# A change to a kernel

A Trainium2 kernel in raw Bass. Each change is traced through the code before it is run; then its result is given, and at the end why.

## The inputs

From the reference program:

~~~python
D_MODEL = 1024
BATCH = 1
SEQ = 256
DEPTH = 4
DEC_BATCH = 8
DEC_SEQ = 8
PAST_LEN = 2048
PAGE_SIZE = 128
N_MIXERS = 3
LAYER_MIXER = tuple(i % N_MIXERS for i in range(DEPTH))
N_RWKV = LAYER_MIXER.count(0)
N_MLA = LAYER_MIXER.count(1)
N_GDN = LAYER_MIXER.count(2)
N_VRES = max(N_RWKV - 1, 0)
NORM_EPS = 1e-6
RW_N = 64
RW_H = D_MODEL // RW_N
RW_DECAY_LORA = 64
RW_A_LORA = 64
RW_V_LORA = 32
RW_G_LORA = 160
RW_LNX_EPS = 64e-5
MLA_H = 16
MLA_NOPE = 64
MLA_ROPE = 32
MLA_V = 64
MLA_Q_LORA = 512
MLA_KV_LORA = 256
MLA_SCALE = (MLA_NOPE + MLA_ROPE) ** -0.5
ROPE_THETA = 10000.0
Q_BLOCK = 128
GDN_QK_H = 8
GDN_V_H = 16
GDN_DK = 128
GDN_DV = 128
GDN_QK_DIM = GDN_QK_H * GDN_DK
GDN_V_DIM = GDN_V_H * GDN_DV
GDN_CONV_DIM = 2 * GDN_QK_DIM + GDN_V_DIM
GDN_IN = GDN_CONV_DIM + GDN_V_DIM + 2 * GDN_V_H
GDN_CONV = 4
GDN_CHUNK = 64
D_FF = 2816
FFN_CONV = 3
kernel_name = 'hybrid_rwkv7_mla_gdn_convffn_step'
~~~

The reference program's inputs, by name, type and shape:

~~~text
x_prompt: float32 [1, 256, 1024]
x_sample: float32 [8, 8, 1024]
state_rwkv_wkv: float32 [2, 8, 16, 64, 64]
state_rwkv_shift: float32 [2, 8, 1024]
cache_mla_latent: float32 [1, 160, 128, 256]
cache_mla_krope: float32 [1, 160, 128, 32]
state_gdn_S: float32 [1, 8, 16, 128, 128]
state_gdn_conv: float32 [1, 8, 3, 4096]
state_ffn_conv: float32 [4, 8, 2, 5632]
page_table: int32 [8, 16]
norm_w: float32 [4, 4, 1024]
rw_mu: float32 [2, 6, 1024]
rw_wrkv: float32 [2, 3, 1024, 1024]
rw_w0: float32 [2, 1024]
rw_w1: float32 [2, 1024, 64]
rw_w2: float32 [2, 64, 1024]
rw_a0: float32 [2, 1024]
rw_a1: float32 [2, 1024, 64]
rw_a2: float32 [2, 64, 1024]
rw_v0: float32 [1, 1024]
rw_v1: float32 [1, 1024, 32]
rw_v2: float32 [1, 32, 1024]
rw_g1: float32 [2, 1024, 160]
rw_g2: float32 [2, 160, 1024]
rw_kk: float32 [2, 1024]
rw_ka: float32 [2, 1024]
rw_rk: float32 [2, 16, 64]
rw_lnx_w: float32 [2, 1024]
rw_lnx_b: float32 [2, 1024]
rw_wo: float32 [2, 1024, 1024]
mla_w_in: float32 [1, 1024, 800]
mla_q_norm: float32 [1, 512]
mla_kv_norm: float32 [1, 256]
mla_w_qb: float32 [1, 512, 1536]
mla_w_uk: float32 [1, 256, 16, 64]
mla_w_uv: float32 [1, 256, 16, 64]
mla_wo: float32 [1, 1024, 1024]
gdn_w_in: float32 [1, 1024, 6176]
gdn_conv_w: float32 [1, 4, 4096]
gdn_a_log: float32 [1, 16]
gdn_dt_bias: float32 [1, 16]
gdn_norm_w: float32 [1, 128]
gdn_wo: float32 [1, 2048, 1024]
ffn_w_up: float32 [4, 1024, 5632]
ffn_conv_w: float32 [4, 3, 5632]
ffn_conv_b: float32 [4, 5632]
ffn_w_down: float32 [4, 2816, 1024]
~~~

## The kernel

This version passes the check below. Parts that the changes do not touch are left out, as marked.

~~~python
from contextlib import ExitStack
import numpy as np
import concourse.bass as bass
from concourse import mybir
F32 = mybir.dt.float32
I32 = mybir.dt.int32
ALU = mybir.AluOpType
ACT = mybir.ActivationFunctionType
AX = mybir.AxisListType
P = 128
D, SEQ, DEC, STEPS = 1024, 256, 8, 8
DEPTH, DFF = 4, 2816
# ... lines 13 to 28 left out
def constants():
# ... lines 30 to 42 left out
    for lev in range(6):
        w, row, col = 2 ** lev, i[:, None] % 64, np.arange(64)[None, :]
        if lev == 0:
            cols["hlev0"] = (row // 2 == col // 2) & (row % 2 == 0) & (col % 2 == 1)
# ... lines 47 to 72 left out
    for mla in (False, True):
        at, out, off = {}, [], 0
        for k, v in cols.items():
            if (k in ("swap", "spread", "group4", "causal", "causal8", "cos", "sin")) == mla:
                v = np.asarray(v, np.float32)
                at[k] = (off, v.shape[1])
                off += v.shape[1]
# ... lines 80 to 82 left out
CONST_AT, CONST, MLA_CONST_AT, MLA_CONST = constants()
# ... lines 84 to 92 left out
SHARED = {
# ... lines 94 to 97 left out
    "rwkv_inverse_products": "amm pmm imm invt_done",
# ... lines 99 to 130 left out
    "rwkv_chunk_sums": "am p inv y state m0 z sam m_new",
# ... lines 132 to 162 left out
    def to(self, name, step, n=1):
        sem = SEMAPHORE_OF.get(name, name)
        self.count[sem] = self.count.get(sem, 0) + n
        self.found[name, step] = self.count[sem]
        return self.sem(sem), n
    def at(self, name, step):
        return self.sem(SEMAPHORE_OF.get(name, name)), (self.values[name, step] if self.values else 1)
def build(nc, io, values, layers=DEPTH):
    ctx = ExitStack()
    with ctx:
        sig = Signals(nc, ctx, values)
        to, at = sig.to, sig.at
# ... lines 175 to 194 left out
        A = sb("arena", [P, AR])
        def const(name, a=0, b=None):
            off, n = CONST_AT[name]
            return C[:, off + a:off + (n if b is None else b)]
# ... lines 199 to 204 left out
        def arena(off, *dims):
            n = int(np.prod(dims))
            assert off + n <= AR, (off, n, AR)
            ap = A[:, off:off + n]
# ... lines 209 to 215 left out
        ident, ones, onesB = const("ident"), const("ones"), const("onesB")
# ... lines 217 to 225 left out
        def add_rows(key, parts, p0=0):
            i = len(plan)
            loads, off = [], 0
            for src in parts:
                r, n = src.shape
                loads.append((W[p0:p0 + r, i % NS, off:off + n], src))
                off += n
# ... lines 233 to 888 left out
        def act_loads(act):
            act.dma_start(C[:, 0:2 * P], io["const"][:, 0:2 * P]).then_inc(*to("const_in", 0, 16))
# ... lines 891 to 895 left out
            act.dma_start(C[:, 2 * P:NCONST], io["const"][:, 2 * P:NCONST]).then_inc(*to("const_rest", 0, 16))
# ... lines 897 to 1006 left out
        def unit(u):
            o = u0 + u * U
            return dict(am=arena(o, 4, 256), tv=arena(o + 1024, 4, 192), p=arena(o + 1792, 4, 64), off=arena(o + 2048, 4, 64),
# ... lines 1010 to 1238 left out
        def dve_rwkv(dve, l):
# ... lines 1240 to 1295 left out
            for m in range(MT):
                ins = dve.tensor_tensor_scan(block(B7)[:, m, :], const("seg64"), block(BR)[:, m, :], 0.0, ALU.mult, ALU.add)
# ... lines 1298 to 1303 left out
            for b in (B7, BR):
                part = block(b)[:, :, SEQ:NT].rearrange("p m (b s) -> p m b s", b=DEC)
                ins = dve.tensor_tensor(part, part, GE[:, :, 4:12].unsqueeze(3).broadcast_to([P, MT, DEC, 8]), ALU.subtract)
# ... lines 1307 to 1388 left out
            return (i, el * 64) if kind == "p" else (4 * i + el, SEQ)
        def levels(n):
            return range(6 if n < 8 else 3)
        def unit_of(n, l=0):
            return (UNIT if l in rw_of else GUNIT)[n % 4]
        def chunk_part(k):
            return divmod(k, 3)
        def unit_free(n, el):
            return ("ymm", (n - 4, el)) if 4 <= n < 10 else None
        def chunk_at(g, lev):
            return (lev if lev < 4 else None) if g == 0 else {2: 0, 3: 1, 5: 2}.get(lev) if g < 4 else None
        EA = [arena(u0 + 4 * U + 1024 * i, 4, P) for i in range(2)]
        ER = [arena(u0 + 4 * U + 1024 * i + 512, 4, P) for i in range(2)]
        def ea_er(s):
            base = u0 + 4 * U + 1024 * s
            return A[:, base:base + 1024].rearrange("p (x c h g t) -> p x c h g t", x=2, c=4, h=2, g=4)
        def ea_r(tile, t0):
            return A[:, BA * BLK:BA * BLK + 2 * BR * BLK].rearrange("p (x n) -> p x n", x=2)[:, :, tile * NT + t0:tile * NT + t0 + 64]
        def pe_pair_in(pe, l, j):
            pe.wait_ge(*at(f"sin{j}", (l, j)))
            ps = bank(pe, ("sin", l, j), ("m0", (l, j)))
            for g in range(4):
                ins = pe.transpose(ps[:, g * P:(g + 1) * P], SIN[j][:, g, :], ident)
            ins.then_inc(*to("sin_turned", (l, j)))
        def pe_pair_read(pe, l, j):
            ps = bank(pe, ("z", l, j), ("z", (l, j)))
            pe.wait_ge(*at("er", (l, j // 4)))
            pe.wait_ge(*at("m0", (l, j)))
            out = ps[:, 0:256].rearrange("p (x h g t) -> p x h g t", x=2, h=2, g=4)
            for g in range(4):
                ins = mm(pe, out[:, :, :, g, :], M0[j % 4][:, g * P:(g + 1) * P], ea_er(j // 4)[:, :, j % 4, :, g, :], True, True)
            ins.then_inc(*to("z_done", (l, j)))
        def pe_pair_out(pe, l, j):
            ps = bank(pe, ("sout", l, j), ("sout", (l, j)))
            pe.wait_ge(*at("m_new", (l, j)))
            for g in range(4):
                ins = pe.transpose(ps[:, g * P:(g + 1) * P], M0[j % 4][:, g * P:(g + 1) * P], ident)
            ins.then_inc(*to("sout_turned", (l, j)))
        def act_pair_out(act, l, j):
            act.wait_ge(*at("sout_turned", (l, j)))
            act.activation(SIN[j], of(("sout", l, j)).rearrange("p (g n) -> p g n", g=4), ACT.Copy).then_inc(*to("sout", (l, j)))
        def dve_pair_in(dve, l, j):
            dve.wait_ge(*at("sin_turned", (l, j)))
            dve.tensor_tensor(by_batch(M0[j % 4]), by_batch(of(("sin", l, j))),
                              GE[:, j, 4:12].unsqueeze(2).broadcast_to([P, DEC, 64]), ALU.mult).then_inc(*to("m0", (l, j)))
        def dve_pair_read(dve, l, j):
            dve.wait_ge(*at("z_done", (l, j)))
            dve.tensor_tensor(ZB[j % 2].rearrange("p u (a c) -> p (u a) c", c=16),
                              of(("z", l, j))[:, 0:256].rearrange("p (a c) -> p a c", c=16),
                              const("zmask").unsqueeze(1).broadcast_to([P, 16, 16]), ALU.mult).then_inc(*to("z", (l, j)))
        by_batch = lambda ap: ap.rearrange("p (b n) -> p b n", b=DEC)
        SIN = [by.rearrange("p (g n) -> p g n", g=4) for by in
               [SMALL[:, 96 + 512 * i:608 + 512 * i] for i in range(3)] + [h_flat[:, 2048:2560]]
               + [arena(BB * BLK + 4096 + 512 * i, 512) for i in range(4)]]
        M0 = [arena(BB * BLK + 512 * i, 512) for i in range(4)]
        VM = [arena(BB * BLK + 2048 + 512 * i, DEC, 64) for i in range(2)]
        SAM = [arena(BB * BLK + 3072 + 512 * i, DEC, 64) for i in range(2)]
        ZB = [halves[1][:, 512 + 256 * i:768 + 256 * i].rearrange("p (u n) -> p u n", u=2) for i in range(2)]
        PST = halves[1][:, 1024:1152].rearrange("p (u n) -> p u n", u=2)
        def group(g):
            return 2 * g, 2 * g + 1
        def group_steps(g, lev):
            if g == 0:
                return [], []
# ... lines 1453 to 1463 stand in the diff
            def by_half(dst, src):
                return pool.tensor_tensor(dst.rearrange("p c (h t) -> p c h t", h=2),
                                          src.unsqueeze(2).broadcast_to([P, src.shape[1], 2, 64]),
                                          half.unsqueeze(1).unsqueeze(3).broadcast_to([P, src.shape[1], 2, 64]), ALU.mult)
            def sample_ends(s):
                by_half(EA[s], block(BA)[:, 4 * s:4 * s + 4, SEQ:NT])
                by_half(ER[s], block(BR)[:, 4 * s:4 * s + 4, SEQ:NT]).then_inc(*to("er", (l, s)))
            def values(j):
                pool.wait_ge(*at("tv", (l, 8 + j // 4, j % 4)))
                if j >= 2:
                    pool.wait_ge(*at("smm", (l, j - 2)))
# ... lines 1475 to 1482 stand in the diff
                values(j)
        def sp_rwkv_states(sp, l):
            ri = rw_of[l]
            quarters = [(c, side) for c in range(2) for side in range(2)]
            def rows(ap, j, c, side):
                return ap[ri][c::2, 2 * j + side].rearrange("g v k -> v g k")
            def tile(j, c, side):
                return SIN[j][64 * c:64 * c + 64, :, 64 * side:64 * side + 64]
            def load(j):
                for q in quarters:
                    sp.dma_start(tile(j, *q), rows(io["state_rwkv_wkv"], j, *q)).then_inc(*to(f"sin{j}", (l, j), 16))
            sp.wait_ge(*at("lora2_done", (l, "g", 7)))
            if ri:
                sp.wait_ge(*at("lora2_done", (l, "v", 7)))
            for j in range(3):
                load(j)
            sp.wait_ge(*at("bonus_summed", (l, 7)))
            load(3)
            if ri == 0:
                sp.wait_ge(*at("v_first_stored", 0))
            sp.wait_ge(*at("amm", (l, 9, 3)))
            for j in range(4, 8):
                load(j)
            for j in range(8):
                sp.wait_ge(*at("sout", (l, j)))
                for q in quarters:
                    sp.dma_start(rows(io["s_rwkv_wkv"], j, *q), tile(j, *q)).then_inc(*to("sout_stored", (l, j), 16))
        def pe_chunk_in(pe, l, n, el):
            tile, t0 = columns(*batch(n), el)
            b, k, v = [block(i)[:, tile, t0:t0 + 64] for i in (BB, BK, BV)]
            ps = bank(pe, ("tv", l, n, el), ("tv", (l, n, el)))
            for x, m in enumerate((v, b, k)):
                for hs in sides:
                    ins = turn_half(pe, ps[hs, x * 64:(x + 1) * 64], m[hs], hs)
                    if x == 2:
                        ins.then_inc(*to("tv_done", (l, n, el)))
            ps = bank(pe, ("am", l, n, el), ("am", (l, n, el)))
            for x, m in enumerate((b, k)):
                for hs in sides:
                    ins = mm(pe, ps[hs, x * P:(x + 1) * P].rearrange("p (y t) -> p y t", y=2), m[hs], ea_r(tile, t0)[hs], True, True)
                    if x == 1:
                        ins.then_inc(*to("amm", (l, n, el)))
        def pe_level_product(pe, l, n, lev):
            un = unit_of(n, l)
            if lev:
                pe.wait_ge(*at("inv", (l, n, lev - 1)))
            else:
                pe.wait_ge(*at("off", (l, n, 0)))
            if lev > 1:
                ps = bank(pe, ("invt", l, n, lev - 1), ("invt", (l, n, lev - 1)))
                for el in range(4):
                    for hs in sides:
                        ins = turn_half(pe, ps[hs, el * 64:el * 64 + 64], un["inv"][hs, el, 0:64], hs)
                        if el == 3:
                            ins.then_inc(*to("invt_done", (l, n, lev - 1)))
            ps = bank(pe, ("p", l, n, lev), ("p", (l, n, lev)) if lev else ("inv", (l, n, 0)))
            for el in range(4):
                for hs in sides:
                    out, off = ps[hs, el * 64:el * 64 + 64], (un["am"][hs, el, 0:64] if lev else un["off"][hs, el, :])
                    if lev:
                        ins = mm(pe, out, off, un["inv"][hs, el, 0:64], True, True)
                    else:
                        ins = turn_half(pe, out, off, hs)
                    if el == 3:
                        ins.then_inc(*to("pmm", (l, n, lev)))
# ... lines 1548 to 1560 left out
        def pe_chunk_step(pe, l, j, k):
# ... lines 1562 to 1564 left out
            if part == 0:
# ... lines 1566 to 1573 left out
                for hs in sides:
                    mm(pe, ps[hs, 0:64], un["am"][hs, c, P:192], un["tv"][hs, c, 0:64], not c, True)\
# ... lines 1576 to 1581 left out
            else:
# ... lines 1583 to 1586 left out
                for hs in sides:
                    mm(pe, out[hs, 0:64], un["tv"][hs, c, 0:64], un["am"][hs, c, 192:256], not c, False)
# ... lines 1589 to 1594 left out
                for hs in sides:
                    mm(pe, out[hs, 0:64], SAB[hs, u, :], un["am"][hs, c, 64:P], False, True).then_inc(*to("ymm", (l, j, c)))
# ... lines 1597 to 1601 left out
        def pe_rwkv_chunks(pe, l):
            pe.wait_ge(*at("prepared", (l, 7)))
            for el in range(4):
                for n in group(0):
                    pe_chunk_in(pe, l, n, el)
            for g in range(5):
                for lev in levels(2 * g):
                    first, second = group_steps(g, lev)
                    for n in group(g):
# ... lines 1611 to 1613 left out
                    if chunk_at(g, lev) is not None:
                        for n in group(g + 1):
# ... lines 1616 to 1618 left out
                    if lev:
                        for n in group(g):
# ... lines 1621 to 1625 left out
                if g:
                    for j in group(g - 1):
                        pe_prompt_state(pe, l, j)
                if 0 < g < 4:
                    for n in group(g + 1):
                        pe_chunk_in(pe, l, n, 3)
            pe_rwkv_samples(pe, l)
        def pe_rwkv_samples(pe, l):
            i2 = const("i2")
            def updates(j):
                s, el = divmod(j, 4)
                tv, am = unit_of(8 + s)["tv"][:, el, :], unit_of(8 + s)["am"][:, el, :]
# ... lines 1638 to 1642 left out
                for hs in sides:
                    mm(pe, of(("ym", l, "s", j))[hs, 0:64], SAB[hs, j % 2, :], am[hs, 64:P], False, True).then_inc(*to("ymm", (l, "s", j)))
            for j in range(8):
# ... lines 1646 to 1648 left out
                tv, am = un["tv"][:, el, :], un["am"][:, el, :]
                ps = bank(pe, ("rhs", l, "s", j), ("rhs", (l, "s", j)))
                pe.wait_ge(*at("am", (l, n, el)))
                pe.wait_ge(*at("tv", (l, n, el)))
                for hs in sides:
                    mm(pe, ps[hs, 0:64], am[hs, P:192], tv[hs, 0:64], True, False)
# ... lines 1655 to 1674 left out
                for hs in sides:
                    mm(pe, ps[hs, 0:64], tv[hs, 0:64], am[hs, 192:256], False, False)
# ... lines 1677 to 1717 left out
        def act_rwkv_chunks(act, l):
            act.wait_ge(*at("prepared", (l, 7)))
            act.wait_ge(*at("bonus_summed", (l, 7)))
            for el in range(4):
                for n in group(0):
                    act_chunk_in(act, l, n, el)
            for g in range(5):
                for lev in levels(2 * g):
                    first, second = group_steps(g, lev)
                    if lev:
                        for n in group(g):
# ... lines 1729 to 1731 left out
                    if chunk_at(g, lev) is not None:
                        for n in group(g + 1):
# ... lines 1734 to 1736 left out
                if g:
                    for j in group(g - 1):
                        act_prompt_state(act, l, j)
                if 0 < g < 4:
                    for n in group(g + 1):
                        act_chunk_in(act, l, n, 3)
            act_rwkv_samples(act, l)
        def act_rwkv_samples(act, l):
            for j in range(8):
                act.wait_ge(*at("rhs_done", (l, "s", j)))
                act.activation(RHS[:, j % 2, :], of(("rhs", l, "s", j))[:, 0:64], ACT.Copy).then_inc(*to("rhs", (l, "s", j)))
                act.wait_ge(*at("sam", (l, j)))
                act.activation(SAB[:, j % 2, :], of(("sa", l, "s", j))[:, 0:64], ACT.Copy).then_inc(*to("sa", (l, "s", j)))
                if j:
                    act_pair_out(act, l, j - 1)
            act_pair_out(act, l, 7)
        def dve_chunk_in(dve, l, n, el):
            if unit_free(n, el):
                step, key = unit_free(n, el)
                dve.wait_ge(*at(step, (l,) + key))
            dve.wait_ge(*at("amm", (l, n, el)))
            dve.tensor_tensor(unit_of(n)["am"][:, el, :].rearrange("p (x n) -> p x n", x=2),
                              of(("am", l, n, el))[:, 0:256].rearrange("p (x n) -> p x n", x=2),
                              const("amask_" + batch(n)[0]).unsqueeze(1).broadcast_to([P, 2, P]), ALU.mult)\
               .then_inc(*to("am", (l, n, el)))
        def dve_level(dve, l, n, lev):
            idb = const("i2").unsqueeze(1).broadcast_to([P, 4, 64])
            un = unit_of(n, l)
            four = lambda key: of(key)[:, 0:256].rearrange("p (a b) -> p a b", a=4)
            if lev == 0:
                dve.wait_ge(*at("pmm", (l, n, 0)))
                dve.tensor_tensor(un["inv"][:, :, 0:64], four(("p", l, n, 0)), idb, ALU.add)
                dve.tensor_tensor(un["inv"][:, :, 64:P], un["off"], idb, ALU.add).then_inc(*to("inv", (l, n, 0)))
                return
            dve.wait_ge(*at("inv", (l, n, lev - 1)))
            dve.wait_ge(*at("imm", (l, n, lev)))
            first = 64 if lev == levels(n)[-1] else 0
            if first:
                dve.wait_ge(*at("invt", (l, n, lev - 1)))
            part = un["inv"][:, :, first:first + 64]
            dve.tensor_tensor(part, part, four(("imm", l, n, lev)), ALU.add).then_inc(*to("inv", (l, n, lev)))
        def dve_level_product(dve, l, n, lev):
            un = unit_of(n, l)
            dve.wait_ge(*at("pmm", (l, n, lev)))
            dve.tensor_tensor(un["p"], of(("p", l, n, lev))[:, 0:256].rearrange("p (a b) -> p a b", a=4),
                              const(f"low{lev}").unsqueeze(1).broadcast_to([P, 4, 64]), ALU.mult).then_inc(*to("p", (l, n, lev)))
        def dve_chunk_step(dve, l, j, k):
            u = j % 4
            c, part = chunk_part(k)
            if part < 2:
                return
            dve.wait_ge(*at("mg", (l, j, c)))
            if c == 0:
                if j >= 4:
                    dve.wait_ge(*at("pstate_turned", (l, j - 4)))
                ins = dve.tensor_copy(MST[:, u, :], MG[:, u, :])
            else:
                dve.wait_ge(*at("state", (l, j, c - 1)))
                ins = dve.scalar_tensor_tensor(out=MST[:, u, :], in0=MST[:, u, :], scalar=GE[:, j, c:c + 1],
                                               in1=MG[:, u, :], op0=ALU.mult, op1=ALU.add)
            ins.then_inc(*to("state", (l, j, c)))
            dve.wait_ge(*at("ymm", (l, j, c)))
            dve.tensor_copy(block(BR)[:, j, c * 64:c * 64 + 64], of(("ym", l, j, c))[:, 0:64]).then_inc(*to("y", (l, j, c)))
        def dve_rwkv_chunks(dve, l):
            for el in range(4):
# ... lines 1802 to 1807 stand in the diff
                        (dve_level_product if lev else dve_level)(dve, l, n, lev)
                    for j, k in first:
                        dve_chunk_step(dve, l, j, k)
                    if chunk_at(g, lev) is not None:
                        for n in group(g + 1):
                            dve_chunk_in(dve, l, n, chunk_at(g, lev))
                    if g == 4 and lev:
                        if lev == 1:
                            dve.wait_ge(*at("decay_end", l))
                        dve_pair_in(dve, l, lev - 1)
                    if lev:
                        for n in group(g):
                            dve_level(dve, l, n, lev)
                    for j, k in second:
                        dve_chunk_step(dve, l, j, k)
                if 0 < g < 4:
                    for n in group(g + 1):
                        dve_chunk_in(dve, l, n, 3)
            dve_rwkv_samples(dve, l)
        def dve_rwkv_samples(dve, l):
            def updates(j):
                dve.wait_ge(*at("smm", (l, j)))
                dve.tensor_tensor(M0[j % 4], M0[j % 4], of(("smm", l, j)), ALU.add).then_inc(*to("m_new", (l, j)))
                dve.wait_ge(*at("ymm", (l, "s", j)))
                dve.tensor_copy(block(BR)[:, j, SEQ:NT], of(("ym", l, "s", j))[:, 0:64]).then_inc(*to("y", (l, "s", j)))
            dve_pair_read(dve, l, 0)
            for u in range(2):
                dve.wait_ge(*at(f"pstate_stored{u}", (l, 6 + u)))
            for j in range(8):
                if j + 2 < 8:
                    dve_pair_in(dve, l, j + 2)
                if j + 1 < 8:
                    dve_pair_read(dve, l, j + 1)
                if j:
                    updates(j - 1)
                dve.wait_ge(*at("sa_done", (l, "s", j)))
                dve.tensor_tensor(SAM[j % 2], of(("sa", l, "s", j))[:, 0:64].unsqueeze(1).broadcast_to([P, DEC, 64]),
                                  const("batch8").unsqueeze(2).broadcast_to([P, DEC, 64]), ALU.mult).then_inc(*to("sam", (l, j)))
            updates(7)
        GQ = arena(0, 8, NT)
        K0, V0 = 8 * NT, 8 * NT + 8 * 640
        KD = [arena(K0 + 640 * i, 5, 2, 64) for i in range(8)]
        OV = [arena(V0 + 640 * i, 5, 2, 64) for i in range(8)]
        Z = arena(5 * BLK, 16, NT)
        g0 = 7 * BLK
        XG = arena(g0, 4, 348)
        CTG, CVG, EXG, GDG = (arena(g0 + 1392 + i * 688, 2, 344) for i in range(4))
        ZE = arena(g0 + 4144, 2, NT)
        TAP3 = arena(g0 + 6600, 2, 344)
        TAILG = arena(g0 + 4784, 864)
        TOUTG = arena(g0 + 5648, 7, P)
        ROWS = MID[0:16, :, :]
        GU = 2048
        def gunit(u):
            o = g0 + u * GU
            return dict(aq=arena(o, 4, 64), am=arena(o + 256, 4, 64), off=arena(o + 512, 4, 64), p=arena(o + 768, 4, 64),
                        vb=arena(o + 1024, 4, P), kg=arena(o + 1536, 4, P), inv=UNIT[u]["inv"])
        GUNIT = [gunit(u) for u in range(4)]
        o_ = g0 + 4 * GU
        EQ = [arena(o_ + 512 * u, 2, SEQ) for u in range(4)]
        GS = [arena(o_ + 2048 + 256 * u, 2, P) for u in range(4)]
        GLS = arena(o_ + 3072, GH, DEC)
        GLP = arena(o_ + 3200, 4, 2, 4)
        TOK = arena(o_ + 3232, 5, 5, 8)
# ... lines 1872 to 1937 left out
        def pe_gdn(pe, l):
# ... lines 1939 to 1991 left out
            for n in group(0):
                pe_gdn_in(pe, l, n)
            for g in range(5):
                for lev in levels(2 * g):
                    first, second = group_steps(g, lev)
                    for n in group(g):
# ... lines 1998 to 2002 left out
                    if lev:
                        for n in group(g):
                            pe_level_update(pe, l, n, lev)
                    if g >= 2 and lev in (1, 2):
                        pe_gdn_norm(pe, 0, group(g - 2)[lev - 1])
                    for n, k in second:
                        pe_gdn_step(pe, l, n, k)
                if 0 < g < 4:
                    for n in group(g + 1):
# ... lines 2012 to 2024 left out
        def pe_gdn_in(pe, l, n):
            sel = lambda i: GSEL[:, 2 * i:2 * i + 2, :].rearrange("p h t -> p (h t)")
            ps = bank(pe, ("gch", n), ("am", (l, n, 3)))
# ... lines 2028 to 2036 left out
            if n < 8:
                ps = bank(pe, ("eg", n), ("g_eg", n))
                for x in range(2):
                    h = 2 * n + x
                    ins = mm(pe, ps[:, x * SEQ:x * SEQ + SEQ], ident[:, h:h + 1].broadcast_to([P, P]), MID[:, 3, 0:SEQ], True, True)
# ... lines 2042 to 2089 left out
        def pe_gdn_norm(pe, s, i, which=None):
# ... lines 2091 to 2094 left out
        def pe_gdn_decayed(pe, i):
# ... lines 2096 to 2098 left out
            for x in range(2):
                h = 2 * i + x
                ins = mm(pe, ps[:, 0:256].rearrange("p (k x t) -> p k x t", k=2, x=2)[:, :, x, :], ident[:, h:h + 1].broadcast_to([P, P]),
# ... lines 2102 to 2153 left out
        def act_gdn(act, l):
# ... lines 2155 to 2226 left out
            act_gdn_in(act, group(0))
            for g in range(5):
                for lev in levels(2 * g):
                    first, second = group_steps(g, lev)
                    if lev:
                        for n in group(g):
# ... lines 2233 to 2237 left out
                    if g >= 2 and lev < 2:
                        act_gdn_square(act, 0, group(g - 2)[lev])
                    if g >= 2 and lev in (1, 2):
                        act_gdn_rstd(act, 0, group(g - 2)[lev - 1])
                    for n, k in second:
                        act_gdn_step(act, n, k)
                if g:
                    for n in group(g - 1):
# ... lines 2246 to 2249 left out
                if 0 < g < 4:
                    act_gdn_in(act, group(g + 1))
# ... lines 2252 to 2353 left out
        def dve_gdn(dve, l):
# ... lines 2355 to 2373 left out
                    dve.tensor_tensor(KD[t - 8][:, :, 1, :], src, factor, ALU.mult)
                dve.scalar_tensor_tensor(out=src, in0=src, scalar=float(P ** -0.5) if t < 8 else 1.0, in1=factor,
                                         op0=ALU.mult, op1=ALU.mult).then_inc(*to("qk_normed", t))
            for t in range(32):
                w = lambda tap: par("gdn_conv_w", tap * 32 + t)
                x = XG[:, t % 4, :]
                dve.wait_ge(*at(gxp(t), t))
                dve.wait_ge(*at("gxp_state", t))
                if t:
                    dve.wait_ge(*at("gconv", t - 1))
                dve.wait_ge(*at("gtap3", t))
                dve.scalar_tensor_tensor(out=CTG[:, 1, :], in0=x[:, 2:346], scalar=w(2), in1=TAP3[:, t % 2, :],
                                         op0=ALU.mult, op1=ALU.add).then_inc(*to("gtap2", t))
                dve.wait_ge(*at("gtap2", t))
                dve.scalar_tensor_tensor(out=CTG[:, 0, :], in0=x[:, 1:345], scalar=w(1), in1=CTG[:, 1, :],
                                         op0=ALU.mult, op1=ALU.add).then_inc(*to("gtap1", t))
                dve.wait_ge(*at("gtap1", t))
                if t >= 2:
                    dve.wait_ge(*at("g_silu", t - 2))
                dve.scalar_tensor_tensor(out=CVG[:, t % 2, :], in0=x[:, 0:344], scalar=w(0), in1=CTG[:, 0, :],
                                         op0=ALU.mult, op1=ALU.add).then_inc(*to("gconv", t))
                if t:
                    silu(t - 1)
            silu(31)
            R = lambda k: ROWS[:, k, :]
            dve.wait_ge(*at("g_zero", 0))
            dve.wait_ge(*at("gin_done", "dt"))
            dve.tensor_scalar(R(1), of(("gin", "dt"))[0:16, 0:NT], AH[:, 1:2], None, ALU.add).then_inc(*to("g_t", 0))
            dve.wait_ge(*at("g_t", 0))
            dve.scalar_tensor_tensor(out=R(2), in0=R(1), scalar=-1.0, in1=R(1), op0=ALU.mult, op1=ALU.max)\
               .then_inc(*to("g_abs", 0))
            dve.wait_ge(*at("g_e1", 0))
            dve.tensor_scalar(R(0), R(0), 1.0, None, ALU.add).then_inc(*to("g_r", 0))
            dve.wait_ge(*at("g_r", 0))
            dve.reciprocal(R(0), R(0)).then_inc(*to("g_r", 1))
            dve.wait_ge(*at("g_sp", 1))
            dve.scalar_tensor_tensor(out=R(1), in0=R(1), scalar=0.0, in1=R(2), op0=ALU.max, op1=ALU.add)\
               .then_inc(*to("g_r", 2))
            dve.wait_ge(*at("g_r", 2))
            dve.wait_ge(*at("exp_alog", 0))
            dve.tensor_scalar(R(1), R(1), AH[:, 2:3], -1.0, ALU.mult, ALU.mult).then_inc(*to("g_r", 3))
            dve.wait_ge(*at("g_r", 3))
            dve.tensor_tensor_scan(R(3), const("seg64")[0:16, :], R(1), 0.0, ALU.mult, ALU.add).then_inc(*to("g_r", 4))
            dve.wait_ge(*at("g_r", 4))
            pr = R(3)[:, 0:SEQ].rearrange("p (c t) -> p c t", c=4)
            dve.tensor_tensor(R(4)[:, 0:SEQ].rearrange("p (c t) -> p c t", c=4),
                              pr[:, :, 63:64].broadcast_to([16, 4, 64]), pr, ALU.subtract)
            sm = sample(R(3)[:, SEQ:NT])
            dve.tensor_tensor(sample(R(4)[:, SEQ:NT]), sm[:, :, 7:8].broadcast_to([16, DEC, 8]), sm, ALU.subtract)\
               .then_inc(*to("g_rows", 0))
            for t in range(32, 48):
                dve.wait_ge(*at("z_sig", t))
                dve.tensor_tensor(Z[:, t - 32, :], Z[:, t - 32, :], ZE[:, t % 2, :], ALU.mult).then_inc(*to("z_1e", t))
                if t > 32:
                    l2_scale(t - 33)
            l2_scale(15)
            dve.wait_ge(*at("z_1e", 47))
            dve.wait_ge(*at("tok", 0))
            dve.scalar_tensor_tensor(out=TOK[:, T_NBE], in0=TOK[:, T_BETA], scalar=-1.0, in1=TOK[:, T_EG], op0=ALU.mult, op1=ALU.mult)\
               .then_inc(*to("g_nbe", 0))
            dve.tensor_copy(GSEL, ident[:, 0:16].unsqueeze(2).broadcast_to([P, GH, 64])).then_inc(*to("g_sel", 0))
            dve.wait_ge(*at("g_egrow", 0))
            dve.tensor_tensor(R(2)[:, 64:P], R(2)[:, 0:64], R(0)[:, SEQ:NT], ALU.mult).then_inc(*to("g_egb", 0))
            dve.sem_inc(*to("z_silu", 47))
# ... lines 2438 to 2443 stand in the diff
                        (dve_level_product if lev else dve_level)(dve, l, n, lev)
                    for n, k in first:
                        dve_gdn_step(dve, n, k)
                    if g == 0 and lev in (1, 3):
                        dve_gdn_in(dve, l, (2 + lev // 2,))
                    if lev:
                        for n in group(g):
                            dve_level(dve, l, n, lev)
                    for n, k in second:
                        dve_gdn_step(dve, n, k)
                    if g >= 2 and lev in (1, 2):
                        dve_gdn_gate(dve, 0, group(g - 2)[lev - 1])
                if 0 < g < 4:
                    dve_gdn_in(dve, l, group(g + 1))
                if g == 3:
                    for i in range(8):
                        dve_gdn_decayed(dve, i)
            dve_gdn_samples(dve, l)
            dve.wait_ge(*at("g_gated", (1, 7)))
            mixes(dve, DVE_MIX, GMIX[1], Z[:, 8:12, :], Z[:, 12:16, :], ("gwo", 1))
            for c in range(4):
                if c == 3:
                    dve.wait_ge(*at("gs_out4", 11))
                dve_fast_out(dve, ("gwo", c), ("gwo", c - 1) if c else None)
            dve_post_norm(dve, gq + 1, lambda m: ("c21" if m % 2 else "c12", ("gwo", m // 2)))
        def dve_gdn_in(dve, l, members):
            for n in members:
                un = GUNIT[n % 4]
                if n >= 4:
                    dve.wait_ge(*at(*g_unit_free(n)))
                dve.wait_ge(*at("gch_done", n))
                gc = of(("gch", n))[:, SEQ:2 * SEQ]
                for el in range(4):
                    ins = dve.tensor_scalar(un["p"][:, el, :], gc[:, el * 64:el * 64 + 64], tok(T_GC, n, el), 0.0, ALU.subtract, ALU.min)
                ins.then_inc(*to("g_diff", n))
            for n in members:
                un = GUNIT[n % 4]
                dve.wait_ge(*at("g_decay", n))
                dve.wait_ge(*at("kq_done", n))
                kq = of(("kq", n)).rearrange("p (c x t) -> p c x t", c=4, x=2)
                dve.tensor_tensor(un["am"], kq[:, :, 1, :], un["p"], ALU.mult).then_inc(*to("g_am1", n))
                dve.tensor_tensor(un["aq"], kq[:, :, 0, :], un["p"], ALU.mult).then_inc(*to("kq_read", n))
                dve.wait_ge(*at("g_am1", n))
                beta = of(("gch", n))[:, 0:SEQ].rearrange("p (c t) -> p c t", c=4)
                dve.scalar_tensor_tensor(out=un["am"], in0=un["am"], scalar=-1.0, in1=beta, op0=ALU.mult, op1=ALU.mult)\
                   .then_inc(*to("am", (l, n, 3)))
                dve.wait_ge(*at("kq_read", n))
                mask = const("amask_" + ("p" if n < 8 else "s"), 64)
                dve.tensor_tensor(un["aq"], un["aq"], mask.unsqueeze(1).broadcast_to([P, 4, 64]), ALU.mult).then_inc(*to("g_aq", n))
                if n < 8:
                    dve.wait_ge(*at("g_eg", n))
                    dve.tensor_copy(GLP[:, n % 4], EQ[n % 4][:, :, 63:SEQ:64]).then_inc(*to("gl", n))
                    dve.wait_ge(*at("gl", n))
                    dve.tensor_tensor(EQ[n % 4][:, :, 64:SEQ], EQ[n % 4][:, :, 64:SEQ],
                                      GQ[:, n, 64:SEQ].unsqueeze(1).broadcast_to([P, 2, 192]), ALU.mult).then_inc(*to("qg", n))
        def dve_gdn_step(dve, n, k):
            u, un = n % 4, GUNIT[n % 4]
            c, part = chunk_part(k)
            if part == 0 and c:
                dve.wait_ge(*at("ks_done", (n, c)))
                dve.wait_ge(*at("g_nbe", 0))
                dve.scalar_tensor_tensor(out=GR[:, u, :], in0=of(("ks", n, c))[:, 0:P], scalar=tok(T_NBE, n, c), in1=un["vb"][:, c, :],
                                         op0=ALU.mult, op1=ALU.add).then_inc(*to("g_rhs", (n, c)))
            if part == 2:
                for x in range(2):
                    dve.wait_ge(*at("g_mu", (n, c, x)))
                    mu = of(("gmu", n, c, x))[:, 0:P]
                    if c == 0:
                        if n >= 4:
                            dve.wait_ge(*at(f"gps_stored{u}", n - 4))
                        ins = dve.tensor_copy(GS[u][:, x, :], mu)
                    else:
                        ins = dve.scalar_tensor_tensor(out=GS[u][:, x, :], in0=GS[u][:, x, :], scalar=GLP[:, u, x, c:c + 1], in1=mu,
                                                       op0=ALU.mult, op1=ALU.add)
                    ins.then_inc(*to("g_state", (n, c, x)))
        def dve_gdn_decayed(dve, i):
            dve.wait_ge(*at("kqe_done", i))
            ps = of(("kqe", i))[:, 0:256].rearrange("p (k x t) -> p k x t", k=2, x=2)
            dve.tensor_copy(GLS[:, 2 * i:2 * i + 2, :], ps[:, 0, :, 7:64:8])
            dve.tensor_tensor(GQ[:, i, 0:P].rearrange("p (x t) -> p x t", x=2), ps[:, 0],
                              GQ[:, i, SEQ:NT].unsqueeze(1).broadcast_to([P, 2, 64]), ALU.mult)
            dve.tensor_tensor(KD[i][:, 4], ps[:, 1], KD[i][:, 4], ALU.mult).then_inc(*to("kqe", i))
        def dve_gdn_gate(dve, s, i):
            o, z = g_out(s, i), g_gates(s, i)
            dve.wait_ge(*at("gn_rstd", (s, i)))
            dve.scalar_tensor_tensor(out=o, in0=o, scalar=par("gdn_norm_w", 0), in1=NRS[s], op0=ALU.mult, op1=ALU.mult)\
               .then_inc(*to("g_n1", (s, i)))
            dve.wait_ge(*at("g_n1", (s, i)))
            dve.tensor_tensor(z, o, z, ALU.mult).then_inc(*to("g_gated", (s, i)))
        def dve_gdn_samples(dve, l):
            def scale_states(i):
                h = 2 * i
                dve.wait_ge(*at("gks_done", h))
                for g in range(2):
                    part = SGS[h % NSTATE][g]
                    dve.tensor_tensor(part, part, GLS[:, h, 4 * g:4 * g + 4].unsqueeze(2).broadcast_to([P, 4, P]), ALU.mult)\
                       .then_inc(*to("gs_scaled", (h, g)))
            scale_states(0)
            for i in range(8):
                n, el = 8 + i // 4, i % 4
                dve.wait_ge(*at("vt", n))
                for x, hs in enumerate(sides):
                    dve.wait_ge(*at("gks_done", 2 * i + x))
                    dve.tensor_tensor(GR[hs, i % 2, :], GUNIT[n % 4]["vb"][hs, el, :], of(("gks", 2 * i + x))[hs, 0:P], ALU.subtract)\
                       .then_inc(*to("gs_rhs", (i, x)))
                if i in (1, 2):
                    dve_gdn_gate(dve, 0, 5 + i)
                if i + 1 < 8:
                    scale_states(i + 1)
                for g in range(2):
                    for x in range(2):
                        h = 2 * i + x
                        part = SGS[h % NSTATE][g]
                        dve.wait_ge(*at("gs_scaled_a" if x else "gs_scaled", (h, g)))
                        dve.wait_ge(*at("gs_mm", (h, g)))
                        dve.tensor_tensor(part, part, four_states(of(("gsm", h, g))), ALU.add).then_inc(*to("gs_new", (h, g)))
                if i:
                    dve_gdn_gate(dve, 1, i - 1)
            dve_gdn_gate(dve, 1, 7)
        def pool_gdn(pool, l):
            pool.wait_ge(*at("rstd", gq))
            pool.memset(MID, 0.0).then_inc(*to("g_zero", 0))
            pool.memset(XG[:, :, 0:3], 0.0)
            for t in range(32):
                if t >= 4:
                    pool.wait_ge(*at("gconv", t - 4))
                st = gdn_state[:, :].rearrange("p (b j m) -> p b j m", b=DEC, j=3)[:, :, :, t]
                pool.tensor_copy(g_window(t % 4)[:, :, 0:3], st).then_inc(*to("gxp_state", t))
# ... lines 2572 to 2580 stand in the diff
                if h >= 2:
                    pool.wait_ge(*at("gks_done", h - 2))
                for part, src in ((x, KD[i][:, 4, x, :]), (1 - x, GQ[:, i, x * 64:x * 64 + 64])):
                    ins = pool.tensor_copy(kq_blocks(x, part), src.rearrange("p (b t) -> p b t", b=DEC))
                ins.then_inc(*to("kqm", h))
            pool.wait_ge(*at(*g_unit_free(11)))
            pool.wait_ge(*at("kq_done", 7))
            pool.wait_ge(*at("qg", 7))
            for x in range(2):
                pool.memset(KQM[x], 0.0).then_inc(*to("kq_zero", x))
            pool.wait_ge(*at("kq_zero", 1))
            for x in range(2):
                key_query_mask(x)
            for i in range(8):
                n, el = 8 + i // 4, i % 4
                pool.wait_ge(*at("kt", n))
                if i >= 2:
                    pool.wait_ge(*at("gs_mm", (2 * i - 3, 1)))
                pool.tensor_tensor(KGM[i % 2], GUNIT[n % 4]["kg"][:, el, :].unsqueeze(1).broadcast_to([P, DEC, P]),
                                   const("batch8").unsqueeze(2).broadcast_to([P, DEC, P]), ALU.mult).then_inc(*to("kgm", i))
                if i + 1 < 8:
                    for x in range(2):
                        key_query_mask(2 * i + 2 + x)
            half_sums(pool, ("gwo", 0, 0), POOL_SUM)
            pool.wait_ge(*at("g_gated", (1, 3)))
            mixes(pool, POOL_MIX, GMIX[0], Z[:, 0:4, :], Z[:, 4:8, :], ("gwo", 0))
            for i in range(1, 8):
                half_sums(pool, ("gwo",) + divmod(i, 2), POOL_SUM)
        ma = {"n": 0}
        def take(*dims):
            o = ma["n"]
            ma["n"] += int(np.prod(dims))
            return arena(o, *dims)
        CM = take(MLA_CONST.shape[1])
        def mla_const(name, a=0, b=None):
            off, n = MLA_CONST_AT[name]
            return CM[:, off + a:off + (n if b is None else b)]
        LT = take(2, NT)
        KR = take(NT)
        o_qn = ma["n"]
        QN = take(8, NT)
        OLS = arena(o_qn, 2, MH, 64)
        QR = take(4, NT)
        QLS = take(2, DEC, P)
        QRS = take(DEC, P)
        CTOK = take(3, LAT + ROPE)
        VT = take(8, NT)
        RQ = VT[:, 0:2, :]
        o_r1 = ma["n"]
        CQ = take(4, NT)
        UKT = take(8, LAT)
        PSB = arena(o_r1, PAGE * PAGES + 64)
        OL = arena(o_r1 + PAGE * PAGES + 64, LAT)
        o_r2 = ma["n"]
        VTOK = take(2, D)
        PPR = take(3, 384)
        PTP = take(2, 384)
        RT = arena(o_r2 + 2 * D, 2, NT)
        PTS = arena(o_r2, 17, P)
        PGS = take(2, PAGES, LAT)
        h_pages = H[:, :, :].rearrange("p m t -> p (m t)").rearrange("p (j c) -> p j c", c=LAT)
        PGR = take(2, PAGES * ROPE)
        last_pages = take(6, LAT)
        KNM = PGS[:, 1].rearrange("p j c -> p (j c)").rearrange("p (h t) -> p h t", h=MH)
# ... lines 2645 to 3047 left out
        def dve_mla(dve, l):
# ... lines 3049 to 3078 left out
            for i in range(MH + 4):
                if i < MH:
# ... lines 3081 to 3084 left out
                    dve.tensor_tensor(diag, diag, causal.unsqueeze(1).broadcast_to([P, 2, P]), ALU.add).then_inc(*to("p_masked", h))
# ... lines 3086 to 3093 left out
                if i >= 7 and i % 4 == 3:
# ... lines 3095 to 3101 left out
                    dve.tensor_tensor(OTB[g % 2].rearrange("p (n h v) -> p n h v", n=2, h=4),
                                      of(("po", g)).rearrange("p (n h v) -> p n h v", n=2, h=4),
                                      MREC[:, :, 4 * g:4 * g + 4].unsqueeze(3).broadcast_to([P, 2, 4, 64]), ALU.mult)\
                       .then_inc(*to("p_norm", g))
            causal8 = mla_const("causal8")
            for kind, n in mla_order():
                if kind == "turn":
# ... lines 3109 to 3113 left out
                    dve.tensor_tensor(RTB[n % 2].rearrange("p (j t) -> p j t", j=4),
                                      of(("turn", n, 2))[:, 0:P].unsqueeze(1).broadcast_to([P, 4, P]),
                                      mla_const("group4").unsqueeze(2).broadcast_to([P, 4, P]), ALU.mult)\
# ... lines 3117 to 3158 left out
        def pool_mla(pool, l):
# ... lines 3160 to 3163 left out
            pool.tensor_tensor(KRM, KR[:, 0:SEQ].unsqueeze(1).broadcast_to([P, 4, SEQ]),
                               mla_const("group4").unsqueeze(2).broadcast_to([P, 4, SEQ]), ALU.mult).then_inc(*to("krm", 0))
# ... lines 3166 to 3250 left out
def kernel(**inputs):
# ... lines 3252 to 3254 left out
    arrays["const"] = CONST
# ... lines 3256 to 3262 left out
~~~

## The check

Each version is built for the chip and then run in the instruction-level simulator with its race detector on. The run must end, and the outputs must be finite and agree with the reference within bounds. A version can fail by a data race, a semaphore race, a deadlock, NaN or inf, wrong values, a read of memory that it has not written, or a refusal by the build. The simulator fills memory that was never written with NaN and refuses most reads of bytes that still belong to an earlier tile.

## Change 1, to the kernel above

~~~diff
--- before.py
+++ after.py
@@ -1453,11 +1453,11 @@
             count = 12 // len(levels(2 * g))
             steps = [(j, k) for k in range(count * lev, count * (lev + 1)) for j in group(g - 1)]
             return steps[:count], steps[count:]
-        def pool_first_level(pool, l, n):
+        def dve_first_level(dve, l, n):
             un = unit_of(n, l)
-            pool.wait_ge(*at("am", (l, n, 3)))
-            pool.tensor_tensor(un["off"], un["am"][:, :, 0:64], const("hlev0").unsqueeze(1).broadcast_to([P, 4, 64]),
-                               ALU.mult).then_inc(*to("off", (l, n, 0)))
+            dve.wait_ge(*at("am", (l, n, 3)))
+            dve.tensor_tensor(un["off"], un["am"][:, :, 0:64], const("hlev0").unsqueeze(1).broadcast_to([P, 4, 64]),
+                              ALU.mult).then_inc(*to("off", (l, n, 0)))
         def pool_rwkv_chunks(pool, l):
             pool.wait_ge(*at("prepared", (l, 7)))
             half = const("half")
@@ -1475,8 +1475,6 @@
                 pool.tensor_tensor(VM[j % 2], unit_of(8 + j // 4)["tv"][:, j % 4, 0:64].unsqueeze(1).broadcast_to([P, DEC, 64]),
                                    const("batch8").unsqueeze(2).broadcast_to([P, DEC, 64]), ALU.mult).then_inc(*to("vm", (l, j)))
             for g in range(5):
-                for n in group(g):
-                    pool_first_level(pool, l, n)
                 if g in (1, 2):
                     sample_ends(g - 1)
             for j in range(8):
@@ -1802,6 +1800,8 @@
                 for n in group(0):
                     dve_chunk_in(dve, l, n, el)
             for g in range(5):
+                for n in group(g):
+                    dve_first_level(dve, l, n)
                 for lev in levels(2 * g):
                     first, second = group_steps(g, lev)
                     for n in group(g):
@@ -2438,6 +2438,8 @@
             dve.wait_ge(*at("gtail_stored", 0))
             dve_gdn_in(dve, l, group(0))
             for g in range(5):
+                for n in group(g):
+                    dve_first_level(dve, l, n)
                 for lev in levels(2 * g):
                     first, second = group_steps(g, lev)
                     for n in group(g):
@@ -2572,9 +2574,6 @@
                 pool.wait_ge(*at(gxp(t), t))
                 pool.tensor_copy(tailg_p[:, :, t], XG[:, t % 4, 256:259])
                 pool.tensor_copy(tailg_s[:, :, :, t], g_window(t % 4)[:, :, 8:11]).then_inc(*to("gtail", t))
-            for g in range(5):
-                for n in group(g):
-                    pool_first_level(pool, l, n)
             def key_query_mask(h):
                 i, x = divmod(h, 2)
                 pool.wait_ge(*at("kqe", i))
~~~

### Trace

1. Hunks in order.
 - Hunk 1: `pool_first_level` becomes `dve_first_level`. It has the same wait `am (l, n, 3)`, the same read of `un["am"][:, :, 0:64]`, the same write of `un["off"]` and the same increment `off (l, n, 0)`, on another engine.
 - Hunk 2: `pool_rwkv_chunks` loses the call for `n in group(g)`, g = 0..4. `sample_ends` and `values` stay.
 - Hunk 3: `dve_rwkv_chunks` gains the call at the head of each g.
 - Hunk 4: `dve_gdn` gains the same call.
 - Hunk 5: `pool_gdn` loses its ten calls.

2. Are the operands legal on the Vector engine? `un["off"]` is an `arena(o + 2048, 4, 64)` view in RWKV and an `arena(o + 512, 4, 64)` view in GDN, `un["am"]` is an arena view and `const("hlev0")` lies in C, all in SBUF, all [P, 4, 64], all starting at partition 0. They start in one quadrant, so the hang condition of the Vector engine's page in the Trainium skill does not arise. The operands are legal.

3. Does `off` share a semaphore with another producer? The printed SHARED lines name `am p inv y state m0 z sam m_new` and `amm pmm imm invt_done`, neither with `off`. Lines 94-97 and 99-130 are left out, so this is not settled for those lines. All `off` increments in the printed code now come from the Vector engine.

4. Does the Vector engine reach `dve_first_level` with `am` already issued?
 - RWKV, g = 0: the loop `for el in range(4)` has issued `dve_chunk_in` for n = 0, 1 at el 0..3.
 - g = 1: `chunk_at(0, lev)` gave el 0..3 of n = 2, 3 at lev 0..3.
 - g = 2: during g = 1, `{2: 0, 3: 1, 5: 2}` gives el 0, 1, 2 of n = 4, 5, and el 3 follows under `if 0 < g < 4`.
 - g = 4: n = 8, 9 are done in the same way during g = 3.
 The added wait therefore names an earlier instruction of the same queue. It also covers the same-engine read after write, which needs the semaphore.

5. Is there a cycle with the TensorEngine? PE's `pe_level_product` at lev 0 waits `off (l, n, 0)`. The Vector engine issues that after all its work for g - 1, which in the printed lines waits on PE steps that PE queues before level 0 of g (among them `pmm`, `imm`, `amm`, `ymm`). `dve_level` at lev 0 then waits `pmm (l, n, 0)`, after `off`. No cycle appears in the printed lines.

6. Is `un["off"]` overwritten too early when unit n % 4 is reused? For n = 4 the old readers are PE's level-0 turn of n = 0, covered by the Vector engine's earlier wait on `pmm (l, 0, 0)`, and the Vector engine's own add `un["off"], idb`, followed by later waits on `inv (l, 0, 0)`. That closes the reuse.

7. GDN: `dve_gdn_in(dve, l, group(0))` precedes g = 0. n = 2 and 3 are prepared at lev 1 and lev 3 of g = 0, and `group(g + 1)` is prepared after g = 1, 2, 3. Each increments `am (l, n, 3)` before `dve_first_level` of that n. `unit_of(n, l)` selects GUNIT, whose `off` exists. This hunk holds.

8. Which waits left with the removed Pool calls? In RWKV the Pool queue used to wait `am (l, n, 3)` for n = 0..9 before its last loop. After the change its waits are `prepared (l, 7)`, then inside `values(j)` `tv (l, 8 + j // 4, j % 4)`, and for j >= 2 also `smm (l, j - 2)`. Question: does any Pool write rely on the lost waits?

9. `sample_ends(0)` and `sample_ends(1)` read BA and BR sample columns after `prepared`, and write EA and ER at `u0 + 4 * U`. They now run immediately after `prepared (l, 7)`. What held those bytes earlier depends on u0 and on left-out lines, so nothing is concluded here.

10. `values(0)` writes `VM[0] = arena(BB * BLK + 2048, DEC, 64)`, that is floats 2048..2559 counted from the start of block BB. NT is 256 + 64 = 320 and a block holds 8 tiles, so a block spans 2560 floats: tile 6 is 1920..2239 and tile 7 is 2240..2559. Thus VM[0] lies over live columns of `block(BB)`.

11. Who still reads them? `pe_chunk_in` takes `block(i)[:, tile, t0:t0 + 64]` for BB, with `columns` giving `(4 * i + el, SEQ)` for sample batches. For n = 9, i = 1:
 - el = 2 is tile 6, t0 = 256: floats 2176..2239.
 - el = 3 is tile 7, t0 = 256: floats 2496..2559.
 Both ranges lie in VM[0]. PE reads them twice, by `turn_half(pe, ..., m[hs], hs)` for b and by the `amm` product.

12. When does PE read them, and when may Pool write? PE issues n = 8, el 0 at g = 3, lev 2; n = 9, el 2 at lev 5; n = 9, el 3 after the g = 3 levels. `values(0)` waits only `tv (l, 8, 0)`. That is raised after PE's first transposes of n = 8, el 0, three levels before the read at el 2. Pool has no other wait left: the loop `for g in range(5)` now holds only the two `sample_ends`. So Pool may write VM[0] while the PE reads of n = 9, el 2 and 3 are still to come.

13. Did another edge close this? Before, the call for n = 9 waited `am (l, 9, 3)`, raised by a Vector instruction that waits `amm (l, 9, 3)`, raised by the last PE read of block BB. The queue order on Pool then held `values(0)` behind it. The printed SP code waits exactly this, `sp.wait_ge(*at("amm", (l, 9, 3)))`, before loading SIN[4..7] into the same region. No PE line of `pe_chunk_in` waits on `vm`, so nothing orders the two the other way either.

14. `values(1)` writes VM[1] at BB * BLK + 2560, in the next block, after `tv (l, 8, 1)`. Which block that is stands in left-out lines. `values(2)` waits `smm (l, 0)`, which belongs to the samples after g = 4 and is late enough.

15. GDN Pool: after the lost calls come `g_unit_free(11)`, `kq_done 7`, `qg 7` and `kq_zero 1` before `key_query_mask`. No comparable uncovered write shows in the printed lines.

16. Weighing: the operands, counts and order on the Vector engine hold. The fault is the removed ordering. Pool's VM[0] write and PE's reads of `block(BB)` tiles 6 and 7 of n = 9 have no path between them, in the first RWKV layer already. With the write likely to land before the el 2 read, wrong values would also follow, but the unordered accesses are met first by the race detector. The forecast is a data race.

Verdict before the run: it fails with a data race (chance of passing: 4 in 100).

### Result

The version failed with a data race.

~~~text
RaceCondition: Single-core race (core 0)
READ(arena) without proper synchronization with prior op WRITE(arena) which is Pool instruction #10, but this READ is only synchronized with Pool instructions through #4.
Prior Instruction I-34826 :  PL TensorTensor wait:S[rwkv_chunk_copies]>=121 out=[dt.float32@arena_set+4608:[[30942, 128], [1, 512]]] in=[dt.float32@arena_set+18944:[[30942, 128], [0, 8], [1, 64]], dt.float32@consts_set+1344:[[1434, 128], [1, 8], [0, 64]]] op=AluOpType.mult  update:S[vm]++1
Current Instruction I-2729 :  PE Matmult out=[dt.float32@bank7_set+64:[[512, 64], [1, 64]]] in=[dt.float32@consts_set:[[1434, 64], [1, 64]], dt.float32@arena_set+4736:[[30942, 64], [1, 64]]] start_tensor_calc=True stop_tensor_calc=True tile_size=(64, 64) tile_position=(0, 0) 
~~~

## Trying a fix

Steps 12 and 13 found this. Pool's VM[0] write at 4608 covers PE's read at 4736, which is 2176 floats into BB: n = 9, el = 2. Pool must again follow the `am` steps; waits in its g loop also restore the order before `sample_ends`.

~~~diff
--- before.py
+++ after.py
@@ -1476,4 +1476,6 @@
                                    const("batch8").unsqueeze(2).broadcast_to([P, DEC, 64]), ALU.mult).then_inc(*to("vm", (l, j)))
             for g in range(5):
+                for n in group(g):
+                    pool.wait_ge(*at("am", (l, n, 3)))
                 if g in (1, 2):
                     sample_ends(g - 1)
~~~

`am (l, 9, 3)` follows `amm (l, 9, 3)`, PE's last read of BB, so `values(0)` and `values(1)` come after every such read. Pool waits exactly as it did before the change, and the Vector engine raises `am` without needing `vm` or `er`, so no cycle arises. What remains is a hidden second fault: `off` sharing a semaphore on a left-out line, or a GDN write that relied on the removed Pool waits. Both look unlikely. Chance of passing: 85 in 100.

The patched version passed the check.

The run confirms that the missing order was the fault, in the simulator; the patched version was not run on a chip. It cures the fault, with more order than the reported pair needs: one wait on `am (l, 9, 3)` after the g loop would cover `values(0)` (not run). The earlier waits also hold back `sample_ends`; whether its early start is safe depends on left-out lines. "Pool waits exactly as it did" is true of `pool_rwkv_chunks` alone, and "PE's last read of BB" is a read of BK.

## Why change 1 failed

The deciding rule is from the overview of the Trainium skill: engines run in parallel and meet only at semaphores, so unordered access to one memory is a real hazard. Before the change, `pool_first_level` carried the wait that kept `values(0)` behind PE; the write stayed on Pool when the wait left. The TensorE page adds that matmuls complete in program order, so the later increment covers the reads of b. The same reads could return wrong data on a chip too (not run).

The trace in hindsight. The forecast was right. Steps 8 and 10 to 12 decided it, with the missing path that step 13 concludes, and the read named is step 11's first range, 2176..2239.

Two details are false, both in step 13. First, `amm` is "raised by the last PE read of block BB". The increment is under `if x == 1`, the product of k, hence on a read of block BK; the BB product is issued just before it, so the order still follows. Second, SP does not load `SIN[4..7]` "into the same region": they take floats 4096..6143 counted from the start of block BB, which is past that block's 2560 floats, so they share no byte with block BB or with `VM[0]`. SP's wait is only a parallel case.

Step 13's claim that nothing else orders the pair also leaned on the unprinted `bank` helper; the message confirms it. The patched version keeps the moved `off` increments, which settles step 3 for the check. It puts `sample_ends` and `values(1)` back behind `am` waits, so its pass does not answer the questions of steps 9 and 14 about the failing version. Step 15 rested partly on left-out lines; that code passes unchanged.

To carry over. When a block moves from one engine's queue to another, list the waits that leave with it. Then check each later read and write on the old queue against the other engines' accesses to the same memory: where at least one of the two is a write, some remaining path must still order them.
